# A change to a kernel

A Trainium2 kernel in raw Bass. Each change is traced through the code before it is run; then its result is given, and at the end why.

## The inputs

From the reference program:

~~~python
D_MODEL = 1024
BATCH = 1
SEQ = 512
DEPTH = 2
ATTN_HEAD_DIM = 64
ATTN_HEADS = D_MODEL // 128
ATTN_KV_HEADS = ATTN_HEADS // 4
ROPE_DIM = ATTN_HEAD_DIM // 4
ROPE_THETA = 500000.0
WINDOW = 128
ATTN_BLOCK = 128
MLSTM_HEAD_DIM = 128
MLSTM_HEADS = D_MODEL // 256
MLSTM_CHUNK = 64
CONV_WIDTH = 4
N_EXPERTS = 16
N_GROUPS = 4
EXPERTS_PER_GROUP = N_EXPERTS // N_GROUPS
TOP_K = 2
D_FF_EXPERT = D_MODEL // 2
MOE_BLOCK = 256
EPS = 1e-6
ATTN_Q_W = ATTN_HEADS * ATTN_HEAD_DIM
ATTN_KV_W = ATTN_KV_HEADS * ATTN_HEAD_DIM
MLSTM_W = MLSTM_HEADS * MLSTM_HEAD_DIM
IN_WIDTHS = (ATTN_Q_W, ATTN_KV_W, ATTN_KV_W, 2 * MLSTM_W, MLSTM_W, MLSTM_HEADS, MLSTM_HEADS, MLSTM_W, D_MODEL, D_MODEL)
D_IN = ATTN_Q_W + 2 * ATTN_KV_W + 4 * MLSTM_W + 2 * MLSTM_HEADS + 2 * D_MODEL
kernel_name = "hybrid_swa_mlstm_grouped_moe_trunk"
~~~

The reference program's inputs, by name, type and shape:

~~~text
x: float32 [1, 512, 1024]
c: float32 [1, 1024]
positions: int32 [1, 512]
ada_w: float32 [2, 1024, 6144]
ada_b: float32 [2, 6144]
norm_mix_w: float32 [2, 1024]
norm_ffn_w: float32 [2, 1024]
w_in: float32 [2, 1024, 4872]
b_igate: float32 [2, 4]
b_fgate: float32 [2, 4]
q_norm_w: float32 [2, 64]
k_norm_w: float32 [2, 64]
sinks: float32 [2, 8]
conv_w: float32 [2, 4, 1024]
conv_b: float32 [2, 1024]
mlstm_norm_w: float32 [2, 512]
w_attn_up: float32 [2, 512, 1024]
w_mlstm_up: float32 [2, 512, 1024]
w_out: float32 [2, 1024, 1024]
router_w: float32 [1024, 16]
router_bias: float32 [16]
w_gate: float32 [2, 16, 1024, 512]
w_up: float32 [2, 16, 1024, 512]
w_down: float32 [2, 16, 512, 1024]
~~~

## The kernel

This version passes the check below. Parts that the changes do not touch are left out, as marked.

~~~python
from contextlib import ExitStack
import numpy as np
import concourse.bass as bass
from concourse import mybir
ALU = mybir.AluOpType
ACT = mybir.ActivationFunctionType
F32 = mybir.dt.float32
BF16 = mybir.dt.bfloat16
I32 = mybir.dt.int32
U32 = mybir.dt.uint32
AX = mybir.AxisListType
P = 128
# ... lines 13 to 15 left out
MB = 64
RING = 6
BUF = 3
HEAD_ADA = 4
STREAM = [(0, c) for c in range(HEAD_ADA, 12)] + [(1, c) for c in range(HEAD_ADA)]
N_OWN = 8
ADA_AT = {("mqk", 3): 0, ("mqk", 5): 1, ("mqk", 7): 2, ("mv", 1): 3, ("mv", 3): 4, ("mo", 1): 5, ("mo", 3): 6,
          ("ya", 1): 7, ("yb", 1): 8, ("yb", 3): 9, ("yb", 5): 10, ("yb", 7): 11}
# ... lines 24 to 30 stand in the diff
    for m in range(8):
        o += [("mqk", m)]
# ... lines 33 to 55 left out
def trunk(nc, x, c, positions, ada_w, ada_b, norm_mix_w, norm_ffn_w, w_in, b_igate, b_fgate,
          q_norm_w, k_norm_w, sinks, conv_w, conv_b, mlstm_norm_w, w_attn_up, w_mlstm_up, w_out,
          router_w, router_bias, w_gate, w_up, w_down, out):
    _, S, D = x.shape
    DEPTH = ada_w.shape[0]
    NT = S // P
    KD = D // P
# ... lines 63 to 67 left out
    HM = b_igate.shape[1]
    DM = 128
    E = router_w.shape[1]
    NG = 4
    EG = E // NG
# ... lines 73 to 79 left out
    GI = group_order(NT, HM, HM)
# ... lines 81 to 83 left out
    with ExitStack() as ctx:
        def sb(name, shape, dt=F32):
            return ctx.enter_context(nc.sbuf_tensor(name, shape, dt))
        ring = sb("weight_ring", [P, RING, 4096])
        xs = sb("x_tokens", [P, NT, D])
        regA = sb("regA", [P, NT * D])
        hT = sb("h_features", [P, KD, S])
        regB = sb("regB", [P, 6 * S])
        regP = sb("regP", [P, 2 * 2 * 512])
# ... lines 93 to 95 left out
        xn = regA[:, :].rearrange("p (i d) -> p i d", i=NT)
# ... lines 97 to 110 left out
        prm = regP[:, 1024:1024 + P]
        crow = regP[0:KD, 1024 + P:1024 + 2 * P]
        rt = regP[:, 0:1024]
# ... lines 114 to 129 left out
        yb = mflat[:, 3072:3584]
        zeros = vaug[:, :, :, :].rearrange("p a b c -> p (a b c)")[:, 0:D]
        rows4 = mflat[0:HM, D:D + 6 * S].rearrange("p (r t) -> p r t", r=6)
        yg = [hT[:, :, :].rearrange("p a b -> p (a b)").rearrange("p (i d) -> p i d", i=NT), xn]
# ... lines 134 to 145 left out
        ident = sb("ident", [P, P])
# ... lines 147 to 161 left out
        pc = sb("param_cols", [P, P])
        modc = sb("mod_cols", [P, 48])
        modn = sb("next_mod_cols", [P, 16])
        A1 = sb("scale1", [P, KD])
# ... lines 166 to 168 left out
        g2bc = sb("g2_rows", [P, 512])
# ... lines 170 to 183 left out
        Mb = sb("assigned_bf16", [P, NT, E], BF16)
        slot_u = sb("slot_index", [P, 2, NT], U32)
        wsel = sb("gate_weights", [P, 2, NT])
        tabs = sb("block_tables", [1, 64], I32)
        ps = [ctx.enter_context(nc.psum_tensor(f"bank{b}", [P, 512], F32)) for b in range(8)]
# ... lines 189 to 219 stand in the diff
        xn_ready, qk_ready, qk_sq = lsem("xn_ready"), lsem("qk_ready"), lsem("qk_sq")
        s_ready, s_read, m_ready, e_ready, p_norm, pt_ready, pt_evac, o_ready, o_evac = (lsem(n) for n in (
            "s_ready", "s_read", "m_ready", "e_ready", "p_norm", "pt_ready", "pt_evac", "o_ready", "o_evac"))
        rows_ready = lsem("rows_ready")
        gates_f, stack_zero = lsem("gates_f"), lsem("stack_zero")
        ma_ready, ma_act, w_ready, mb_ready, ic_ready, c_upd, hm_ready = (lsem(n) for n in (
# ... lines 226 to 236 stand in the diff
            return ap[bass.ds(l, 1)]
# ... lines 238 to 245 left out
        def item(l, name):
            if name in COLS:
                c0, w = COLS[name]
                return slot(name, 8, w), cols8(w_in, l, c0, w)
            if name in ("wo0", "wo1"):
                r = 512 * int(name[2])
                return slot(name, 4, D), lay(w_out, l)[:, r:r + 512, :].rearrange("a (k p) n -> p (a k) n", p=P)
            return slot(name, 4, D), cols8({"ya": w_attn_up, "yb": w_mlstm_up}[name], l, 0, D)
        def of(w, l, e):
            return w.rearrange("l e (k p) f -> (l e) p k f", p=P)[bass.ds(l * E + e, 1)].rearrange("a p k f -> p (a k) f")
        def blocks_through(eng, e):
# ... lines 257 to 271 stand in the diff
        def wait_head(eng, sem, t, each, k):
            if isinstance(t, int):
# ... lines 274 to 288 stand in the diff
            def params(l):
                def rows(dst, src):
                    sp.dma_start(dst, src).then_inc(params_in, 16)
# ... lines 292 to 307 left out
            with nc.allow_non_contiguous_dma(reason="positions by token"):
                sp.dma_start(rt[:, 0:NT].bitcast(I32), positions.rearrange("a (i p) -> p (a i)", p=P)).then_inc(const_in, 16)
# ... lines 310 to 318 stand in the diff
            params(0)
            sp.dma_start(xs[:, :, :], x.rearrange("a (i p) d -> p (a i) d", p=P)).then_inc(x_in, 16)
# ... lines 321 to 334 stand in the diff
                    if n:
                        sp.wait_ge(mid_ready, n)
                    sp.dma_start(ada_w8[:, 1:KD, :], src[:, 1:KD, :]).then_inc(ada_in, 16)
# ... lines 338 to 348 stand in the diff
                load_ada(0)
                with sp.If(l == 0):
                    sp.wait_ge(zeroed, 3)
# ... lines 352 to 376 stand in the diff
                    sp.dma_start(up_w[p], of(w_up, l, e)).then_inc(w_gu[p], 16)
                def load_expert(p, e):
                    wait_reg(sp, gu_ready, blocks_through(sp, e - BUF))
                    load_gate(p, e)
                    load_up(p, e)
# ... lines 382 to 389 stand in the diff
                load_gate(1, 1)
                load_ada(11)
                sp.wait_ge(mid_ready, len(STREAM))
                sp.dma_start(xs[:, :, :], xsave.rearrange("(i p) d -> p i d", p=P)).then_inc(x_back, 16)
# ... lines 394 to 400 left out
                sp.wait_ge(pj_ready, GI[("rl", 0)] + 1)
# ... lines 402 to 407 stand in the diff
                for e in range(E // BUF * BUF, E):
# ... lines 409 to 423 stand in the diff
            po = nc.gpsimd
# ... lines 425 to 457 left out
            def power(n, dst, src):
                pool.wait_ge(pow_ask, n)
                w = src.shape[1]
                po.tensor_tensor(dst, src, nhalf[:, 0:w], ALU.pow).then_inc(pow_done, 1)
            def head_power(t):
                for i in range(NT):
# ... lines 464 to 471 stand in the diff
                for i in range(NT):
                    power(5 + i, fin[:, 8:12], fin[:, 4:8])
                for j in range(KD):
                    pool.wait_ge(tb_sum, j + 1)
                    po.tensor_tensor(merged[:, j, :], merged[:, j, :], tb[:, j % 2, :], ALU.add).then_inc(merged_ready, 1)
# ... lines 477 to 487 left out
                through(pool, "wo", 2 * NT - 1)
# ... lines 489 to 501 stand in the diff
                with pool.Fori(1, E // BUF) as i:
                    for p in range(BUF):
# ... lines 504 to 517 stand in the diff
            act.wait_ge(dve_const, 1)
            ac.activation(sinr[:, :, :].rearrange("p i f -> p (i f)"), rt[:, 64:96], ACT.Sin).then_inc(act_const, 1)
            ac.activation(cosr[:, :, :].rearrange("p i f -> p (i f)"), rt[:, 96:128], ACT.Sin).then_inc(act_const, 1)
            act.wait_ge(c_cols, 1)
# ... lines 522 to 531 left out
            def head_rows(t):
                for j in range(HEAD_ADA):
                    wait_head(act, head_sum, t, HEAD_ADA, j + 1)
                    if j >= 2:
                        wait_head(act, head_bc, t, HEAD_ADA, j - 1)
# ... lines 537 to 554 stand in the diff
                    ac.activation(small[:, 512:640], bank[:, 0:128], ACT.Square).then_inc(free, 1)
                bank, free = ready(act, "gates")
                act.wait_ge(head_bc, HEAD_ADA)
# ... lines 558 to 586 left out
                def att_exp(u):
                    n, g = u // HKV, u % HKV
                    lo = 0 if n else P
                    act.wait_ge(m_ready, u + 1)
                    a = att[:, u % 2, :]
                    for h in range(4):
                        ac.activation(prob[:, u % 2, h, lo:256], prob[:, u % 2, h, lo:256], ACT.Exp,
                                      bias=a[:, 4 + h:5 + h], accum_out=a[:, 8 + h:9 + h])
# ... lines 595 to 652 left out
                def m_act_b(u):
                    c_, h = u // HM, u % HM
                    act.wait_ge(mb_ready, u + 1)
                    if c_ > 0:
                        if u >= HM + 2:
                            act.wait_ge(c_upd, u - 1)
                        ac.activation(icb[:, u % 2, :], ps[4 + u % 2][:, 256:256 + DM + 1], ACT.Copy,
                                      scale=colR[:, c_, 1, h:h + 1]).then_inc(ic_ready, 1)
# ... lines 661 to 680 left out
                for k in range(1, KD, 2):
                    bank, free = ready(act, "h2T", k)
                    ac.activation(hT[:, k, :], bank[:, :], ACT.Identity, scale=A2[:, k:k + 1],
                                  bias=modc[:, 24 + k:25 + k]).then_inc(free, 1)
# ... lines 685 to 687 left out
                bank, free = ready(act, "lg")
# ... lines 689 to 694 stand in the diff
                        last = ac.activation(xT[:, k, :], ps[2][:, MB * k:MB * k + MB], ACT.Identity,
                                             scale=A2[:, k:k + 1], bias=modc[:, 24 + k:25 + k])
                    last.then_inc(xt_evac_a, 1)
# ... lines 698 to 733 left out
                wait_reg(act, xg_in[0], ((nb + 4) // 2) * 16)
# ... lines 735 to 741 stand in the diff
            pe.wait_ge(const_in, 16 * 4)
            pe.wait_ge(pool_const, 2)
            te.transpose(ps[2][:, 0:KD], crow, ident[0:KD, 0:KD]).then_inc(c_cols, 1)
            pe.wait_ge(act_const, 3)
            pe.wait_ge(dve_const, 3)
            def column_sums(bank, rows):
                for q in range(4):
                    ins = te.matmul(bank[:, q:q + 1], rows[:, P * q:P * q + P], ones[:, 0:1], start=True, stop=True)
# ... lines 750 to 756 stand in the diff
                        pe.wait_ge(head_in[j], 16)
# ... lines 758 to 763 left out
                        ins.then_inc(head_sum, 1)
# ... lines 765 to 775 stand in the diff
                        pe.wait_ge(pj_free[g % 2], g // 2)
                    return pj[g % 2]
                def mod_sum(n):
                    pe.wait_ge(mid_ready, n + 1)
                    bank = take("ada", n)
                    if STREAM[n][1] in (4, 5, 10, 11):
                        ins = te.matmul(bank[:, :], ones[:, :], sum_buf(n), start=True, stop=True)
# ... lines 783 to 799 stand in the diff
                        ins = te.matmul(bank[:, 0:w], hT[:, k, P * i:P * i + P], wv[:, k, :], start=(k == 0), stop=(k == KD - 1))
# ... lines 801 to 815 stand in the diff
                    g = k % 4
                    ins = te.matmul(bank[32 * g:32 * g + 32, :], wgz[:, k, :], hT[:, k, :], start=(k < 4), stop=(k >= 4))
                ins.then_inc(pj_ready, 1)
                def qk_transposes(i):
                    pe.wait_ge(qk_ready, i + 1)
                    for name, c0, n in (("qT", 0, 4), ("kT", 4, 2)):
# ... lines 822 to 824 left out
                        ins.then_inc(pj_ready, 1)
# ... lines 826 to 832 stand in the diff
                    if u >= 1:
# ... lines 834 to 950 left out
                pe.wait_ge(merged_ready, 8)
# ... lines 952 to 959 stand in the diff
                                            slot(f"wo{k // 4}", 4, D)[:, k % 4, 512 * h:512 * h + 512], start=(k == 0), stop=(k == KD - 1))
                        ins.then_inc(pj_ready, 1)
# ... lines 962 to 987 left out
                for j in range(NT):
                    ins = te.matmul(bank[:, E * NT:E * NT + E], onesb[:, :], Mb[:, j, :], start=(j == 0), stop=(j == NT - 1))
# ... lines 990 to 995 stand in the diff
                        ins = te.transpose(ps[(2, 6)[k % 2]][:, MB * k:MB * k + MB], xg[p][:, P * k:P * k + P],
                                           ident[MB * p:MB * p + MB, MB * p:MB * p + MB])
                    ins.then_inc(xt_ready, 1)
# ... lines 999 to 1051 left out
                pe.wait_ge(ht_evac, nb)
                pe.wait_ge(y_taken, nb)
                last = (E - 1) % BUF
                wait_reg(pe, w_dn[last], (l + 1) * (HELD[last] * DN[last]))
# ... lines 1056 to 1062 stand in the diff
            cstep = [0]
            def clink(ins):
# ... lines 1065 to 1103 left out
            def hlink(ins):
                hn[0] += 1
                ins.then_inc(head_step, 1)
                dve.wait_ge(head_step, hn[0])
            def head_norm(t, i):
                wait_head(dve, head_sq, t, NT, i + 1)
                hlink(ve.tensor_scalar(ss[:, i:i + 1], ss[:, i:i + 1], 1.0 / D, EPS, ALU.mult, ALU.add))
# ... lines 1111 to 1117 stand in the diff
                ve.sem_inc(mod_ready, 1)
# ... lines 1119 to 1130 stand in the diff
                    n[0] += 1
                    ins.then_inc(dve_step, 1)
                    dve.wait_ge(dve_step, n[0])
# ... lines 1134 to 1137 left out
                def mod_chunk(n):
# ... lines 1139 to 1142 left out
                    elif j in (4, 5):
                        h = j - 4
# ... lines 1145 to 1151 stand in the diff
                    ve.sem_inc(free, 1)
                    if j == 9:
                        link(ve.tensor_tensor(modc[:, 24:40], modc[:, 24:40], pc[:, 84:100], ALU.add))
                        link(ve.scalar_tensor_tensor(A2[:, :], modc[:, 32:40], 1.0, pc[:, 8:16], ALU.add, ALU.mult))
                def sum_ada(n):
# ... lines 1157 to 1160 left out
                        link(ve.scalar_tensor_tensor(acc, ada_w8[:, k, :], cz[:, k, 0:1], acc, ALU.mult, ALU.add))
                    ve.sem_inc(mid_ready, 1)
# ... lines 1163 to 1171 stand in the diff
                    dve.wait_ge(pj_free[g % 2], g // 2 + 1)
                    dve.wait_ge(pj_free[1 - g % 2], (g - 1) // 2 + 1)
# ... lines 1174 to 1210 left out
                def att_max(u):
                    nb_, g = u // HKV, u % HKV
                    lo = 0 if nb_ else P
# ... lines 1214 to 1311 left out
                def m_state(u):
# ... lines 1313 to 1320 left out
                    kv = ps[6 + u % 2][:, 0:DM + 1]
# ... lines 1322 to 1327 left out
                def m_finish(c_):
# ... lines 1329 to 1339 left out
                    mo = mo_t[:, c_, :].rearrange("p (h n) -> p h n", h=HM)
# ... lines 1341 to 1365 left out
                for j in range(8):
# ... lines 1367 to 1370 left out
                    ve.sem_inc(free, 1)
                    ve.sem_inc(tb_sum, 1)
                    if ("yb", j) in ADA_AT:
                        mod_chunk(ADA_AT["yb", j])
                    if j % 2 == 0:
                        sum_ada(N_OWN + j // 2)
                dve.wait_ge(x_back, 16)
                for i in range(NT):
                    for h in range(2):
                        bank, free = ready(dve, "wo", 2 * i + h)
                        link(ve.scalar_tensor_tensor(regP[:, 0:512], bank[:, :], 0.5, g1bc[:, 512 * h:512 * h + 512], ALU.mult, ALU.mult))
                        ve.sem_inc(free, 1)
                        link(ve.tensor_tensor(xs[:, i, 512 * h:512 * h + 512], xs[:, i, 512 * h:512 * h + 512], regP[:, 0:512], ALU.add))
                    ve.sem_inc(x_upd, 1)
# ... lines 1385 to 1394 left out
                s_, sel = r(0, 64), r(64, 64)
# ... lines 1396 to 1422 left out
                og, tmp, red, ing, o1, o2 = r(256, 16), r(272, 16), r(288, 4), r(292, 16), r(308, 16), r(324, 16)
                first_max(og, gs, tmp, red)
                big = r(340, 64)
                link(ve.tensor_tensor(big.rearrange("p (g j) -> p g j", j=EG), v4, og.unsqueeze(2).to_broadcast([P, NT * NG, EG]), ALU.mult))
                link(ve.tensor_reduce(ing.rearrange("p (i j) -> p i j", j=EG), big.rearrange("p (i g j) -> p i j g", g=NG, j=EG), AX.X, ALU.add))
# ... lines 1428 to 1448 stand in the diff
                link(ve.tensor_copy(cnt, bank[:, 0:80]))
                link(ve.tensor_tensor(cmp.rearrange("p (e k) -> p e k", k=7), cnt[:, 64:80].unsqueeze(2).to_broadcast([P, E, 7]),
                                      thr[:, :].unsqueeze(1).to_broadcast([P, E, 7]), ALU.is_gt))
                link(ve.tensor_reduce(nbk, cmp.rearrange("p (e k) -> p e k", k=7), AX.X, ALU.add))
# ... lines 1453 to 1474 stand in the diff
                    for k in range(1, KD, 2):
                        last = ve.tensor_scalar(xT[:, k, :], ps[6][:, MB * k:MB * k + MB], A2[:, k:k + 1], modc[:, 24 + k:25 + k], ALU.mult, ALU.add)
                    last.then_inc(xt_evac_d, 1)
# ... lines 1478 to 1483 stand in the diff
                ve.tensor_tensor(hx, ps[3][64:P, :], hsil[64:P, :], ALU.mult).then_inc(hx_ready, 1)
                dve.wait_ge(xt_ready, 2)
                xt_dve()
                with dve.Fori(0, nb1) as b:
# ... lines 1488 to 1492 left out
                    dve.wait_ge(y_ready, b + 1)
                    dve.wait_ge(y_out, b * 32 + 32)
                    y_row()
# ... lines 1496 to 1521 stand in the diff
        "q_norm_w", "k_norm_w", "sinks", "conv_w", "conv_b", "mlstm_norm_w", "w_attn_up", "w_mlstm_up",
        "w_out", "router_w", "router_bias", "w_gate", "w_up", "w_down"]
def kernel(**inputs):
# ... lines 1525 to 1528 left out
    for name in _INS:
        a = np.ascontiguousarray(inputs[name])
        arrays[f"in_{name}_dram"] = a
        args.append(nc.dram_tensor(f"in_{name}_dram", a.shape, mybir.dt.from_np(a.dtype), kind="ExternalInput").ap())
    args.append(nc.dram_tensor("out_0_dram", inputs["x"].shape, F32, kind="ExternalOutput").ap())
# ... lines 1534 to 1536 left out
~~~

## The check

Each version is built for the chip and then run in the instruction-level simulator with its race detector on. The run must end, and the outputs must be finite and agree with the reference within bounds. A version can fail by a data race, a semaphore race, a deadlock, NaN or inf, wrong values, a read of memory that it has not written, or a refusal by the build. The simulator fills memory that was never written with NaN and refuses most reads of bytes that still belong to an earlier tile.

## Change 1, to the kernel above

~~~diff
--- before.py
+++ after.py
@@ -24,7 +24,7 @@
 def group_order(NT, NH, HM):
     def sums(name, i):
         return [("ada", ADA_AT[name, i])] if (name, i) in ADA_AT else []
-    o = [("h1T", k) for k in range(8)]
+    o = []
     for i in range(NT):
         o += [("q", i), ("kv", i)]
     o += [("gates", 0)]
@@ -189,31 +189,36 @@
         pj = ps[0:2]
         att_s = [ps[2], ps[3]]
         att_t = [ps[4], ps[5]]
-        cleared = []
+        mix_sems, moe_sems = [], []
         def lsem(name):
             s = ctx.enter_context(nc.semaphore(name))
-            cleared.append(s)
+            mix_sems.append(s)
+            return s
+        def esem(name):
+            s = ctx.enter_context(nc.semaphore(name))
+            moe_sems.append(s)
             return s
         def gsem(name):
             return ctx.enter_context(nc.semaphore(name))
         const_in, pool_const, dve_const, act_const = (gsem(n) for n in (
             "const_in", "pool_const", "dve_const", "act_const"))
-        zeroed, rows_zeroed, c_cols, x_in, meet_a, meet_b = (gsem(n) for n in (
-            "zeroed", "rows_zeroed", "c_cols", "x_in", "meet_a", "meet_b"))
+        zeroed, rows_zeroed, c_cols, x_in = (gsem(n) for n in ("zeroed", "rows_zeroed", "c_cols", "x_in"))
+        mix_done, mix_cleared, moe_done, moe_cleared = (gsem(n) for n in ("mix_done", "mix_cleared", "moe_done", "moe_cleared"))
         params_in, scattered = gsem("params_in"), gsem("scattered")
         head_in = [gsem(f"head_in{n}") for n in range(HEAD_ADA)]
         head_sum, head_row, head_bc, head_read, param_cols, mod_ready = (gsem(n) for n in (
             "head_sum", "head_row", "head_bc", "head_read", "param_cols", "mod_ready"))
         head_sq, head_ask, head_pow, head_xn, head_step = (gsem(n) for n in (
             "head_sq", "head_ask", "head_pow", "head_xn", "head_step"))
-        yg_in = [gsem(f"yg_in{i}") for i in range(NT)]
+        yg_in = [[gsem(f"yg_in{k}_{i}") for i in range(NT)] for k in range(2)]
         w_dn = [gsem(f"w_down{p}") for p in range(BUF)]
         HELD = [len(range(p, E, BUF)) for p in range(BUF)]
-        early_in = {n: gsem(f"{n}_in") for n in ("q", "kv", "mqk0")}
-        item_in = {n: lsem(f"{n}_in") for n in ("mqk1", "mv", "mo", "ga0", "ga1", "ya", "yb", "gb0", "gb1", "wo0", "wo1")}
+        item_in = {n: lsem(f"{n}_in") for n in ("q", "kv", "mqk0", "mqk1", "mv", "mo", "ga0", "ga1", "ya", "yb",
+                                                "gb0", "gb1", "wo0", "wo1")}
         x_kept = gsem("x_kept_out")
         ada_in, x_back = lsem("ada_in"), lsem("x_back")
-        xg_in, y_out = [lsem("xg_in0"), lsem("xg_in1")], lsem("y_out")
+        xg_in, y_out = [esem("xg_in0"), esem("xg_in1")], esem("y_out")
+        g2_in, h1_ready, h1_low, h1_high = (lsem(n) for n in ("g2_in", "h1_ready", "h1_low", "h1_high"))
         pj_ready, mid_ready = lsem("pj_ready"), lsem("mid_ready")
         pj_free = [lsem("pj_free0"), lsem("pj_free1")]
         dve_step, pow_ask, pow_done = (lsem(n) for n in ("dve_step", "pow_ask", "pow_done"))
@@ -226,11 +231,11 @@
             "ma_ready", "ma_act", "w_ready", "mb_ready", "ic_ready", "c_upd", "hm_ready"))
         tb_sum, merged_ready, x_upd, ffn_sq = (lsem(n) for n in ("tb_sum", "merged_ready", "x_upd", "ffn_sq"))
         conv_in, conv_z, conv_t = lsem("conv_in"), lsem("conv_z"), lsem("conv_t")
-        routed, tables, combined = lsem("routed"), lsem("tables"), lsem("combined")
+        routed, tables, combined = lsem("routed"), lsem("tables"), esem("combined")
         xt_ready, xt_evac_a, xt_evac_d, gu_ready, sil_ready, hx_ready, ht_ready, ht_evac, y_ready, y_taken = (
-            lsem(n) for n in ("xt_ready", "xt_evac_a", "xt_evac_d", "gu_ready", "sil_ready", "hx_ready",
+            esem(n) for n in ("xt_ready", "xt_evac_a", "xt_evac_d", "gu_ready", "sil_ready", "hx_ready",
                               "ht_ready", "ht_evac", "y_ready", "y_taken"))
-        w_gu = [lsem(f"w_gate_up{p}") for p in range(BUF)]
+        w_gu = [esem(f"w_gate_up{p}") for p in range(BUF)]
         DN = (16, 32, 16)
         out_done, passed = gsem("out_done"), gsem("passed")
         def lay(ap, l):
@@ -257,15 +262,14 @@
             return eng.value_load(tabs[0:1, bass.ds(e + 32, 1)], min_val=1, max_val=MAXB)
         def through(eng, name, i):
             eng.wait_ge(pj_ready, GI[(name, i)] + 1)
-        def arrived(eng, l, name):
-            if name in early_in:
-                wait_reg(eng, early_in[name], l * 16 + 16)
-            else:
-                eng.wait_ge(item_in[name], 16)
+        def arrived(eng, name):
+            eng.wait_ge(item_in[name], 16)
         def ready(eng, name, i=0):
             g = GI[(name, i)]
             eng.wait_ge(pj_ready, g + 1)
             return pj[g % 2], pj_free[g % 2]
+        def h1_bank(i, half):
+            return ps[4 + 2 * (i % 2) + half]
         def wait_reg(eng, sem, value):
             eng.wait_ge(sem, value)
             eng.sem_inc(passed, 1)
@@ -274,15 +278,11 @@
                 eng.wait_ge(sem, t * each + k)
             else:
                 wait_reg(eng, sem, t * each + k)
-        def layer_end(eng, l, mine):
-            eng.sem_inc(meet_a, 1)
-            wait_reg(eng, meet_a, l * 5 + 5)
-            for s in mine:
-                eng.sem_clear(s)
-            eng.sem_inc(meet_b, 1)
-            wait_reg(eng, meet_b, l * 5 + 5)
-        def share(n):
-            return cleared[n::5]
+        def start_layer(eng, l):
+            wait_reg(eng, mix_cleared, l + 1)
+        def start_experts(eng, l):
+            eng.sem_inc(mix_done, 1)
+            wait_reg(eng, moe_cleared, l + 1)
         block = ctx.enter_context(nc.Block())
         @block.sync
         def _(sp):
@@ -310,9 +310,9 @@
             sp.dma_start(rbias[:, :], router_bias.rearrange("(a e) -> a e", a=1).to_broadcast([P, E])).then_inc(const_in, 16)
             def load_head(j):
                 sp.dma_start(head_w[j], cols8(ada_w, 0, 512 * j, 512)).then_inc(head_in[j], 16)
-            def load_early(l, name):
+            def load(l, name):
                 dst, src = item(l, name)
-                sp.dma_start(dst, src).then_inc(early_in[name], 16)
+                sp.dma_start(dst, src).then_inc(item_in[name], 16)
             load_head(0)
             sp.wait_ge(zeroed, 2)
             sp.dma_start(rwz[:, :, 0:E], router_w.rearrange("(k p) e -> p k e", p=P)).then_inc(const_in, 16)
@@ -321,14 +321,15 @@
             for j in range(1, HEAD_ADA):
                 load_head(j)
             for name in ("q", "kv", "mqk0"):
-                load_early(0, name)
+                load(0, name)
+            sp.wait_ge(head_sum, HEAD_ADA)
+            for name in ("mqk1", "mv", "mo"):
+                load(0, name)
+            sp.sem_inc(mix_cleared, 1)
             with sp.Fori(0, DEPTH) as l:
                 nxt = nc.s_assert_within(l + 1, 1, DEPTH - 1, skip_runtime_bounds_check_because="used where l < DEPTH - 1 only")
-                sp.dma_start(g2bc[0:64, :], lay(ada_b, l)[:, 5 * D:5 * D + 512].to_broadcast([64, 512])).then_inc(y_out, 16)
-                sp.dma_start(g2bc[64:P, :], lay(ada_b, l)[:, 5 * D + 512:6 * D].to_broadcast([64, 512])).then_inc(y_out, 16)
-                def load(name):
-                    dst, src = item(l, name)
-                    sp.dma_start(dst, src).then_inc(item_in[name], 16)
+                sp.dma_start(g2bc[0:64, :], lay(ada_b, l)[:, 5 * D:5 * D + 512].to_broadcast([64, 512])).then_inc(g2_in, 16)
+                sp.dma_start(g2bc[64:P, :], lay(ada_b, l)[:, 5 * D + 512:6 * D].to_broadcast([64, 512])).then_inc(g2_in, 16)
                 def load_ada(n):
                     ahead, c_ = STREAM[n]
                     src = cols8(ada_w, DEPTH - 1 if ahead else l, 512 * c_, 512)
@@ -338,11 +339,6 @@
                     if 1 <= n <= N_OWN:
                         through(sp, "ada", n - 1)
                     sp.dma_start(ada_w8[:, 0:1, :], src[:, 0:1, :]).then_inc(ada_in, 16)
-                with sp.If(l == 0):
-                    sp.wait_ge(head_sum, HEAD_ADA)
-                load("mqk1")
-                load("mv")
-                load("mo")
                 wait_reg(sp, head_xn, l * NT + NT)
                 sp.dma_start(xsave.rearrange("(i p) d -> p i d", p=P), xs[:, :, :]).then_inc(x_kept, 16)
                 wait_reg(sp, x_kept, l * 16 + 16)
@@ -352,25 +348,29 @@
                     sp.dma_start(xd.rearrange("(n p) d -> p n d", p=P),
                                  zeros.unsqueeze(1).to_broadcast([P, ROWS // P, D])).then_inc(rows_zeroed, 16)
                 through(sp, "q", NT - 1)
-                load("ga0")
+                load(l, "ga0")
+                wait_reg(sp, moe_done, l * 4 + 4)
+                for done in moe_sems:
+                    sp.sem_clear(done)
+                sp.sem_inc(moe_cleared, 1)
                 load_ada(1)
                 load_ada(2)
                 through(sp, "mqk", 7)
-                load("ga1")
+                load(l, "ga1")
                 load_ada(3)
                 load_ada(4)
                 through(sp, "mv", NT - 1)
-                load("ya")
+                load(l, "ya")
                 load_ada(5)
                 load_ada(6)
                 through(sp, "mo", NT - 1)
-                load("yb")
+                load(l, "yb")
                 load_ada(7)
                 load_ada(8)
                 through(sp, "ga", 3)
-                load("gb0")
+                load(l, "gb0")
                 through(sp, "ga", 7)
-                load("gb1")
+                load(l, "gb1")
                 def load_gate(p, e):
                     sp.dma_start(gate_w[p], of(w_gate, l, e)).then_inc(w_gu[p], 16)
                 def load_up(p, e):
@@ -382,8 +382,8 @@
                 through(sp, "ya", 7)
                 load_gate(0, 0)
                 through(sp, "hmT", NT - 1)
-                load("wo0")
-                load("wo1")
+                load(l, "wo0")
+                load(l, "wo1")
                 load_ada(9)
                 load_ada(10)
                 through(sp, "gb", 3)
@@ -402,6 +402,10 @@
                 load_gate(2, 2)
                 sp.wait_ge(xt_ready, 1)
                 load_up(2, 2)
+                wait_reg(sp, mix_done, l * 4 + 4)
+                for done in mix_sems:
+                    sp.sem_clear(done)
+                sp.sem_inc(mix_cleared, 1)
                 with sp.Fori(1, E // BUF) as i:
                     for p in range(BUF):
                         load_expert(p, i * BUF + p)
@@ -409,15 +413,19 @@
                     load_expert(e % BUF, e)
                 with sp.If(l < DEPTH - 1):
                     wait_reg(sp, gu_ready, blocks_through(sp, E - 3))
-                    load_early(nxt, "q")
-                    load_early(nxt, "kv")
+                    load(nxt, "q")
+                    load(nxt, "kv")
                     wait_reg(sp, y_ready, blocks_through(sp, E - 2))
-                    load_early(nxt, "mqk0")
+                    load(nxt, "mqk0")
+                    wait_reg(sp, gu_ready, blocks_through(sp, E - 1))
+                    load(nxt, "mqk1")
+                    load(nxt, "mv")
+                    wait_reg(sp, y_ready, blocks_through(sp, E - 1))
+                    load(nxt, "mo")
                 with sp.If(l == DEPTH - 1):
                     for i in range(NT):
                         sp.wait_ge(combined, i + 1)
                         sp.dma_start(out[0, P * i:P * i + P, :], xs[:, i, :]).then_inc(out_done, 16)
-                layer_end(sp, l, share(0))
             sp.wait_ge(out_done, 16 * NT)
         @block.gpsimd
         def _(pool):
@@ -464,8 +472,10 @@
                     wait_head(pool, head_ask, t, NT, i + 1)
                     po.tensor_tensor(rs[:, i:i + 1], ss[:, i:i + 1], nhalf[:, 0:1], ALU.pow).then_inc(head_pow, 1)
             head_power(0)
+            pool.sem_inc(moe_done, 1)
             with pool.Fori(0, DEPTH) as l:
-                pool.wait_ge(pj_ready, GI[("h1T", KD - 1)] + 1)
+                start_layer(pool, l)
+                pool.wait_ge(h1_ready, 2 * NT)
                 po.memset(rstack[:, :], 0.0).then_inc(stack_zero, 1)
                 for i in range(NT):
                     power(1 + i, rsq[:, 0:10], ssq[:, 0:10])
@@ -489,13 +499,14 @@
                 load_down(2, 2)
                 pool.wait_ge(xn_ready, NT)
                 pool.wait_ge(rows_zeroed, 16)
-                for k in range(2):
-                    pool.wait_ge(routed, 2 + k)
+                for k in (1, 0):
+                    pool.wait_ge(routed, 3 - k)
                     for i in range(NT):
                         po.indirect_dma_start(out=xd, out_offset=bass.IndirectOffsetOnAxis(ap=slot_u[:, k, i:i + 1], axis=0),
                                               in_=xn[:, i, :], in_offset=None).then_inc(scattered, 16)
                 pool.wait_ge(tables, 1)
                 nb = po.value_load(tabs[0:1, 47:48], min_val=E, max_val=MAXB)
+                start_experts(pool, l)
                 def next_down(p, e):
                     wait_reg(pool, y_ready, blocks_through(po, e - BUF))
                     load_down(p, e)
@@ -504,14 +515,14 @@
                         next_down(p, i * BUF + p)
                 for e in range(E // BUF * BUF, E):
                     next_down(e % BUF, e)
-                wait_reg(pool, y_out, nb * 32 + 32)
-                for i in range(NT):
-                    for k in range(2):
+                for k in range(2):
+                    wait_reg(pool, y_out, (nb if k else blocks_through(po, E - 2)) * 32 + 32)
+                    for i in range(NT):
                         po.indirect_dma_start(out=yg[k][:, i, :], out_offset=None, in_=xd,
-                                              in_offset=bass.IndirectOffsetOnAxis(ap=slot_u[:, k, i:i + 1], axis=0)).then_inc(yg_in[i], 16)
+                                              in_offset=bass.IndirectOffsetOnAxis(ap=slot_u[:, k, i:i + 1], axis=0)).then_inc(yg_in[k][i], 16)
                 with pool.If(l < DEPTH - 1):
                     head_power(l + 1)
-                layer_end(pool, l, share(1))
+                pool.sem_inc(moe_done, 1)
         @block.scalar
         def _(act):
             ac = nc.scalar
@@ -537,18 +548,27 @@
                     ac.activation(mrow[:, j % 2, :], pj[j % 2][:, :], ACT.Copy).then_inc(head_row, 1)
             head_norm(0, lambda i: act.wait_ge(x_in, 16))
             head_rows(0)
+            act.sem_inc(moe_done, 1)
             with act.Fori(0, DEPTH) as l:
+                start_layer(act, l)
                 wait_reg(act, mod_ready, l + 1)
-                for k in range(1, KD, 2):
-                    bank, free = ready(act, "h1T", k)
-                    ac.activation(hT[:, k, :], bank[:, :], ACT.Identity, scale=A1[:, k:k + 1],
-                                  bias=modc[:, k:k + 1]).then_inc(free, 1)
+                def h1_evac(i):
+                    act.wait_ge(h1_ready, 2 * i + 1)
+                    for k in range(4):
+                        ins = ac.activation(hT[:, k, P * i:P * i + P], h1_bank(i, 0)[:, P * k:P * k + P], ACT.Identity, scale=A1[:, k:k + 1],
+                                            bias=modc[:, k:k + 1])
+                    ins.then_inc(h1_low, 1)
+                h1_evac(0)
+                h1_evac(1)
                 for i in range(NT):
                     bank, free = ready(act, "q", i)
                     ac.activation(qk_rows[:, i, 0:512], bank[:, :], ACT.Copy)
                     if i >= 1:
                         act.wait_ge(qk_sq, i)
                     ac.activation(small[:, 0:512], bank[:, :], ACT.Square).then_inc(free, 1)
+                    if i == 0:
+                        h1_evac(2)
+                        h1_evac(3)
                     bank, free = ready(act, "kv", i)
                     ac.activation(qk_rows[:, i, 512:640], bank[:, 0:128], ACT.Copy)
                     ac.activation(v_rows[:, i, :], bank[:, 128:256], ACT.Copy)
@@ -689,6 +709,7 @@
                 ac.activation(rt[:, 0:64], bank[:, 0:64], ACT.Exp, scale=-1.0).then_inc(free, 1)
                 act.wait_ge(tables, 1)
                 nb = ac.value_load(tabs[0:1, 47:48], min_val=E, max_val=MAXB)
+                start_experts(act, l)
                 nb1 = ac.value_load(tabs[0:1, 48:49], min_val=E - 1, max_val=MAXB - 1)
                 def xt_act():
                     for k in range(0, KD, 2):
@@ -735,7 +756,7 @@
                 wait_reg(act, xg_in[1], ((nb + 3) // 2) * 16)
                 with act.If(l < DEPTH - 1):
                     head_norm(l + 1, lambda i: act.wait_ge(combined, i + 1))
-                layer_end(act, l, share(2))
+                act.sem_inc(moe_done, 1)
         @block.tensor
         def _(pe):
             te = nc.tensor
@@ -750,7 +771,7 @@
                 return ins
             def param_columns(t):
                 wait_head(pe, params_in, t, 14 * 16, 14 * 16)
-                te.transpose(ps[4][:, 0:P], prm[:, :], ident[:, :]).then_inc(param_cols, 1)
+                te.transpose(ps[2][:, 0:P], prm[:, :], ident[:, :]).then_inc(param_cols, 1)
             def head_mods():
                 for j in range(HEAD_ADA + 1):
                     if j < HEAD_ADA:
@@ -765,11 +786,14 @@
                     if j >= 1:
                         pe.wait_ge(head_row, j)
                         if j >= 3:
-                            pe.wait_ge(head_read, j - 2)
+                            pe.wait_ge(head_read, j - 1)
                         column_sums(ps[2 + (j - 1) % 2], mrow[:, (j - 1) % 2, :]).then_inc(head_bc, 1)
             param_columns(0)
+            pe.wait_ge(head_read, 1)
             head_mods()
+            pe.sem_inc(moe_done, 1)
             with pe.Fori(0, DEPTH) as l:
+                start_layer(pe, l)
                 def take(name, i=0):
                     g = GI[(name, i)]
                     if g >= 2:
@@ -783,17 +807,17 @@
                     else:
                         ins = column_sums(bank, sum_buf(n))
                     ins.then_inc(pj_ready, 1)
-                wait_reg(pe, head_xn, l * NT + NT)
-                for k in range(KD):
-                    bank = take("h1T", k)
-                    for i in range(NT):
-                        ins = te.transpose(bank[:, P * i:P * i + P], xn[:, i, P * k:P * k + P], ident[:, :])
-                    ins.then_inc(pj_ready, 1)
-                g = GI[("h1T", KD - 1)]
-                pe.wait_ge(pj_free[g % 2], g // 2 + 1)
-                pe.wait_ge(pj_free[1 - g % 2], (g - 1) // 2 + 1)
+                def h1_transposes(i):
+                    wait_reg(pe, head_xn, l * NT + i + 1)
+                    if i >= 2:
+                        pe.wait_ge(h1_low, i - 1)
+                        pe.wait_ge(h1_high, i - 1)
+                    for k in range(KD):
+                        ins = te.transpose(h1_bank(i, k // 4)[:, P * (k % 4):P * (k % 4) + P], xn[:, i, P * k:P * k + P], ident[:, :])
+                        if k % 4 == 3:
+                            ins.then_inc(h1_ready, 1)
                 def token_group(name, i, w):
-                    arrived(pe, l, name)
+                    arrived(pe, name)
                     bank = take(name, i)
                     wv = slot(name, 8, w)
                     for k in range(KD):
@@ -801,15 +825,22 @@
                     ins.then_inc(pj_ready, 1)
                 def feature_group(name, m, rhs, kn, w):
                     part = name if w == D else f"{name}{m // (w // P)}"
-                    arrived(pe, l, part)
+                    arrived(pe, part)
                     bank = take(name, m)
                     wv = slot(part, kn, w)
                     c0 = P * (m % (w // P))
                     for k in range(kn):
                         ins = te.matmul(bank[:, :], wv[:, k, c0:c0 + P], rhs[:, k, :], start=(k == 0), stop=(k == kn - 1))
                     ins.then_inc(pj_ready, 1)
-                for i in range(NT):
+                h1_transposes(0)
+                h1_transposes(1)
+                for i in range(NT):
+                    pe.wait_ge(h1_low, i + 1)
+                    pe.wait_ge(h1_high, i + 1)
                     token_group("q", i, 512)
+                    if i == 0:
+                        h1_transposes(2)
+                        h1_transposes(3)
                     token_group("kv", i, 256)
                 bank = take("gates")
                 for k in range(KD):
@@ -826,7 +857,7 @@
                 def att_scores(u):
                     n, g = u // HKV, u % HKV
                     if u == 0:
-                        pe.wait_ge(head_read, HEAD_ADA)
+                        pe.wait_ge(head_read, HEAD_ADA + 1)
                     gi = GI[("kT", n)]
                     pe.wait_ge(pj_free[gi % 2], gi // 2 + 1)
                     pe.wait_ge(pj_free[(gi - 1) % 2], (gi - 1) // 2 + 1)
@@ -952,8 +983,8 @@
                 for i in range(NT):
                     for h in range(2):
                         if h == 0 and i == 0:
-                            arrived(pe, l, "wo0")
-                            arrived(pe, l, "wo1")
+                            arrived(pe, "wo0")
+                            arrived(pe, "wo1")
                         bank = take("wo", 2 * i + h)
                         for k in range(KD):
                             ins = te.matmul(bank[:, :], merged[:, k, P * i:P * i + P],
@@ -990,6 +1021,7 @@
                 ins.then_inc(pj_ready, 1)
                 pe.wait_ge(tables, 1)
                 nb = te.value_load(tabs[0:1, 47:48], min_val=E, max_val=MAXB)
+                start_experts(pe, l)
                 nb1 = te.value_load(tabs[0:1, 48:49], min_val=E - 1, max_val=MAXB - 1)
                 def x_transposes(p):
                     for k in range(KD):
@@ -1056,7 +1088,7 @@
                 down(last)
                 with pe.If(l < DEPTH - 1):
                     param_columns(l + 1)
-                layer_end(pe, l, share(3))
+                pe.sem_inc(moe_done, 1)
         @block.vector
         def _(dve):
             ve = nc.vector
@@ -1111,7 +1143,7 @@
                 ve.sem_inc(head_ask, 1)
             def head_cols(t):
                 wait_head(dve, param_cols, t, 1, 1)
-                hlink(ve.tensor_copy(pc[:, :], ps[4][:, 0:P]))
+                hlink(ve.tensor_copy(pc[:, :], ps[2][:, 0:P]))
             def head_mod(raw):
                 hlink(ve.tensor_tensor(modc[:, 0:16], raw, pc[:, 60:76], ALU.add))
                 hlink(ve.scalar_tensor_tensor(A1[:, :], modc[:, 8:16], 1.0, pc[:, 0:8], ALU.add, ALU.mult))
@@ -1119,12 +1151,15 @@
             for i in range(NT):
                 head_norm(0, i)
             head_cols(0)
+            ve.sem_inc(head_read, 1)
             for j in range(HEAD_ADA):
                 dve.wait_ge(head_bc, j + 1)
                 hlink(ve.tensor_copy(modc[:, 4 * j:4 * j + 4], ps[2 + j % 2][:, 0:4]))
                 ve.sem_inc(head_read, 1)
             head_mod(modc[:, 0:16])
+            dve.sem_inc(moe_done, 1)
             with dve.Fori(0, DEPTH) as l:
+                start_layer(dve, l)
                 n = [0]
                 asks = [0]
                 def link(ins):
@@ -1145,7 +1180,7 @@
                         link(ve.tensor_tensor(g1bc[:, 512 * h:512 * h + 512], bank[:, :], g1bc[:, 512 * h:512 * h + 512], ALU.add))
                     elif j in (10, 11):
                         r = 64 * (j - 10)
-                        dve.wait_ge(y_out, 32)
+                        dve.wait_ge(g2_in, 32)
                         link(ve.tensor_tensor(g2bc[r:r + 64, :], bank[r:r + 64, :], g2bc[r:r + 64, :], ALU.add))
                     else:
                         link(ve.tensor_copy(modc[:, 4 * j:4 * j + 4], bank[:, 0:4]))
@@ -1163,9 +1198,12 @@
                 ve.memset(conv_u[:, :, 0:3], 0.0)
                 ve.tensor_scalar(wmc[:, :], pc[:, 56:60], 0.5, None, ALU.mult)
                 link(ve.tensor_scalar(wqk[:, 0, :], wqk[:, 0, :], HD ** -0.5, None, ALU.mult))
-                for k in range(0, KD, 2):
-                    bank, free = ready(dve, "h1T", k)
-                    ve.tensor_scalar(hT[:, k, :], bank[:, :], A1[:, k:k + 1], modc[:, k:k + 1], ALU.mult, ALU.add).then_inc(free, 1)
+                for i in range(NT):
+                    dve.wait_ge(h1_ready, 2 * i + 2)
+                    for k in range(4, KD):
+                        ins = ve.tensor_scalar(hT[:, k, P * i:P * i + P], h1_bank(i, 1)[:, P * (k - 4):P * (k - 4) + P], A1[:, k:k + 1], modc[:, k:k + 1],
+                                               ALU.mult, ALU.add)
+                    ins.then_inc(h1_high, 1)
                 nh = HQ + HKV
                 for i in range(NT):
                     g = GI[("kv", i)]
@@ -1428,21 +1466,15 @@
                 first_max(o1, ing, tmp, red)
                 link(ve.scalar_tensor_tensor(ing, o1, NEG, ing, ALU.mult, ALU.add))
                 first_max(o2, ing, tmp, red)
-                E1, E2 = r(404, 64), r(468, 64)
-                for Ek, ok in ((E1, o1), (E2, o2)):
-                    for i in range(NT):
-                        ins = ve.tensor_tensor(Ek[:, E * i:E * i + E].rearrange("p (g j) -> p g j", j=EG),
-                                               og[:, 4 * i:4 * i + 4].unsqueeze(2).to_broadcast([P, NG, EG]),
-                                               ok[:, 4 * i:4 * i + 4].unsqueeze(1).to_broadcast([P, NG, EG]), ALU.mult)
+                one, ms = r(404, 64), r(468, 64)
+                link(ve.tensor_tensor(o1, o1, o2, ALU.add))
+                for i in range(NT):
+                    ins = ve.tensor_tensor(one[:, E * i:E * i + E].rearrange("p (g j) -> p g j", j=EG),
+                                           og[:, 4 * i:4 * i + 4].unsqueeze(2).to_broadcast([P, NG, EG]),
+                                           o1[:, 4 * i:4 * i + 4].unsqueeze(1).to_broadcast([P, NG, EG]), ALU.mult)
                 link(ins)
-                link(ve.tensor_tensor(Mb[:, :, :].rearrange("p i e -> p (i e)"), E1, E2, ALU.add))
+                link(ve.tensor_copy(Mb[:, :, :].rearrange("p i e -> p (i e)"), one))
                 ve.sem_inc(routed, 1)
-                for k, Ek in enumerate((E1, E2)):
-                    link(ve.tensor_tensor(big, s_, Ek, ALU.mult))
-                    link(ve.tensor_reduce(wsel[:, k, :], big.rearrange("p (i e) -> p i e", e=E), AX.X, ALU.add))
-                link(ve.tensor_tensor(red, wsel[:, 0, :], wsel[:, 1, :], ALU.add))
-                link(ve.reciprocal(red, red))
-                link(ve.tensor_tensor(wsel[:, :, :], wsel[:, :, :], red.unsqueeze(1).to_broadcast([P, 2, NT]), ALU.mult))
                 bank, free = ready(dve, "rank")
                 cmp, nbk, cum, base = r(532, 112), r(644, 16), r(660, 16), r(676, 16)
                 cnt = r(692, 80)
@@ -1453,22 +1485,35 @@
                 link(ve.tensor_scalar(nbk, nbk, 1.0, None, ALU.add))
                 link(ve.tensor_tensor_scan(cum, ones[:, 0:E], nbk, 0.0, ALU.mult, ALU.add))
                 link(ve.tensor_tensor(base, cum, nbk, ALU.subtract))
-                link(ve.tensor_scalar(base, base, float(MB), None, ALU.mult))
+                link(ve.tensor_scalar(base, base, float(MB), 1.0, ALU.mult, ALU.add))
                 link(ve.tensor_tensor(cnt[:, 0:64].rearrange("p (i e) -> p i e", e=E), cnt[:, 0:64].rearrange("p (i e) -> p i e", e=E),
                                       base.unsqueeze(1).to_broadcast([P, NT, E]), ALU.add))
-                for k, Ek in enumerate((E1, E2)):
-                    link(ve.tensor_tensor(big, cnt[:, 0:64], Ek, ALU.mult))
-                    link(ve.tensor_reduce(red, big.rearrange("p (i e) -> p i e", e=E), AX.X, ALU.add))
-                    link(ve.tensor_copy(slot_u[:, k, :], red))
-                    ve.sem_inc(routed, 1)
-                tb32 = rt[0:1, 0:512]
+                by_token = lambda a: a.rearrange("p (i e) -> p i e", e=E)
+                lo, hi = r(776, 4), r(772, 4)
+                link(ve.tensor_tensor(ms, cnt[:, 0:64], one, ALU.mult))
+                link(ve.tensor_reduce(hi, by_token(ms), AX.X, ALU.max))
+                link(ve.tensor_scalar(slot_u[:, 1, :], hi, 1.0, None, ALU.subtract))
+                ve.sem_inc(routed, 1)
+                link(ve.tensor_reduce(lo, by_token(ms), AX.X, ALU.add))
+                link(ve.tensor_tensor(lo, lo, hi, ALU.subtract))
+                link(ve.tensor_scalar(slot_u[:, 0, :], lo, 1.0, None, ALU.subtract))
+                ve.sem_inc(routed, 1)
+                tb32, first = regP[0:1, 1152:1664], regP[0:1, 1664:1696]
                 link(ve.tensor_tensor(tb32.rearrange("p (b e) -> p b e", e=E), cum[0:1, :].unsqueeze(1).to_broadcast([1, 32, E]),
                                       ioe[:, :].unsqueeze(2).to_broadcast([1, 32, E]), ALU.is_le))
-                link(ve.tensor_reduce(rt[0:1, 512:544], tb32.rearrange("p (b e) -> p b e", e=E), AX.X, ALU.add))
-                ve.tensor_copy(tabs[0:1, 0:32], rt[0:1, 512:544])
+                link(ve.tensor_reduce(first, tb32.rearrange("p (b e) -> p b e", e=E), AX.X, ALU.add))
+                ve.tensor_copy(tabs[0:1, 0:32], first)
                 ve.tensor_copy(tabs[0:1, 32:48], cum[0:1, :])
                 link(ve.tensor_scalar(tabs[0:1, 48:49], cum[0:1, E - 1:E], 1.0, None, ALU.subtract))
                 ve.sem_inc(tables, 1)
+                for k, at in enumerate((lo, hi)):
+                    link(ve.tensor_tensor(by_token(big), by_token(ms), at.unsqueeze(2).to_broadcast([P, NT, E]), ALU.is_equal))
+                    link(ve.tensor_tensor(big, big, s_, ALU.mult))
+                    link(ve.tensor_reduce(wsel[:, k, :], by_token(big), AX.X, ALU.add))
+                link(ve.tensor_tensor(red, wsel[:, 0, :], wsel[:, 1, :], ALU.add))
+                link(ve.reciprocal(red, red))
+                link(ve.tensor_tensor(wsel[:, :, :], wsel[:, :, :], red.unsqueeze(1).to_broadcast([P, 2, NT]), ALU.mult))
+                start_experts(dve, l)
                 nb = ve.value_load(tabs[0:1, 47:48], min_val=E, max_val=MAXB)
                 nb1 = ve.value_load(tabs[0:1, 48:49], min_val=E - 1, max_val=MAXB - 1)
                 def xt_dve():
@@ -1478,6 +1523,7 @@
                 def y_row():
                     ve.tensor_tensor(yb, ps[5][:, :], g2bc[:, :], ALU.mult).then_inc(y_taken, 1)
                 ve.sem_inc(y_taken, 1)
+                ve.sem_inc(y_out, 32)
                 dve.wait_ge(xt_ready, 1)
                 xt_dve()
                 dve.wait_ge(sil_ready, 1)
@@ -1496,26 +1542,30 @@
                 dve.wait_ge(y_ready, nb)
                 dve.wait_ge(y_out, nb * 32)
                 y_row()
-                def combine(i):
-                    dve.wait_ge(yg_in[i], l * 32 + 32)
-                    for k in range(2):
-                        hlink(ve.scalar_tensor_tensor(xs[:, i, :], yg[k][:, i, :], wsel[:, k, i:i + 1], xs[:, i, :], ALU.mult, ALU.add))
-                    ve.sem_inc(combined, 1)
+                def combine(k, i):
+                    dve.wait_ge(yg_in[k][i], l * 16 + 16)
+                    hlink(ve.scalar_tensor_tensor(xs[:, i, :], yg[k][:, i, :], wsel[:, k, i:i + 1], xs[:, i, :], ALU.mult, ALU.add))
                 ve.sem_clear(head_step)
                 with dve.If(l < DEPTH - 1):
                     hn[0] = 0
                     head_cols(l + 1)
                     head_mod(modn[:, :])
                     for i in range(NT):
-                        combine(i)
+                        combine(0, i)
+                    for i in range(NT):
+                        combine(1, i)
+                        ve.sem_inc(combined, 1)
                         if i:
                             head_norm(l + 1, i - 1)
                     head_norm(l + 1, NT - 1)
                 with dve.If(l == DEPTH - 1):
                     hn[0] = 0
                     for i in range(NT):
-                        combine(i)
-                layer_end(dve, l, share(4))
+                        combine(0, i)
+                    for i in range(NT):
+                        combine(1, i)
+                        ve.sem_inc(combined, 1)
+                dve.sem_inc(moe_done, 1)
 def program(nc, args):
     trunk(nc, *args)
 _INS = ["x", "c", "positions", "ada_w", "ada_b", "norm_mix_w", "norm_ffn_w", "w_in", "b_igate", "b_fgate",
~~~

### Trace

1. The diff, hunk by hunk.
 - `group_order`: the eight `("h1T", k)` groups leave the order, so every GI drops by 8.
 - Semaphores: `cleared` splits into `mix_sems` and `moe_sems`. `mix_done`, `mix_cleared`, `moe_done`, `moe_cleared`, `g2_in`, `h1_ready`, `h1_low` and `h1_high` are new. `yg_in` becomes 2 by NT, and `early_in` joins `item_in`.
 - Helpers: `h1_bank` gives banks 4 to 7. `layer_end` gives way to `start_layer` and `start_experts`.
 - SP: prologue loads, `g2bc` DMAs counted on `g2_in`, two clear points, next-layer loads of mqk1, mv and mo. The end-of-layer meeting goes.
 - Pool: scatter order (1, 0), and gather 0 starts after expert E-2.
 - ACT, PE, DVE: h1 by token through banks 4 to 7. Parameter columns move from ps[4] to ps[2].
 - DVE router: `one`, `ms`, `lo`, `hi`; `tb32` moves to regP 1152:1664; `wsel` is computed after `tables`; `combine(k, i)`.

2. Group parity. Eight groups leave, an even number, so g % 2 of each remaining group is kept. `("q", 0)` is g = 0 and `("kv", 0)` is g = 1, and neither waits on `pj_free`. In layer 0, ps[0:2] was read for `head_row`, and PE waits up to `head_row` 4 in `head_mods`. In layer 1, PE has waited on `head_xn`, which follows the combines. This closes.

3. h1 handshake. PE writes token 0 into banks 4 and 5, and token 1 into 6 and 7. `h1_ready` becomes 1, 2, 3, 4. ACT waits 2i+1 for the low bank and DVE waits 2i+2 for the high one. Token 2 reuses banks 4 and 5 after `h1_low` 1 and `h1_high` 1; token 3 waits for 2 and 2. ACT does tokens 0 and 1, then q 0, then tokens 2 and 3; PE does tokens 0 and 1, q 0, then 2 and 3. Can this lock? For token 3 PE needs `h1_low` 2, which ACT supplied before q 0, and `h1_high` 2, which DVE raises after `h1_ready` 4. It closes at `h1_evac(1)`.

4. Does anything overwrite xn before tokens 2 and 3 are transposed? ACT writes `qk_rows[:, 0, 0:512]` and `small` after q 0, while PE still reads `xn[:, 2]` and `xn[:, 3]`. The placement of `qk_rows` and `small` is left out, so no finding. Pool's memset of `rstack` waits `h1_ready` 8, after all the transposes.

5. ps[2] in the prologue. `param_columns(0)` now writes ps[2][:, 0:P], where the c transpose stood. PE waits `act_const` 3 first; two increments come from the Sin activations, and the third can only come after `act.wait_ge(c_cols, 1)`. The exact read is left out, so no fault is shown.
 DVE raises `head_read` to 1 after copying the parameters, and PE waits for 1 before `head_mods`. At j = 3, ps[2] is reused for sum 2: sum 0 has raised it to 2, and the wait is j - 1 = 2. At j = 4 it is 3. `att_scores` waits for 5. This closes.

6. Mixing clear. SP waits `mix_done` l*4+4, fed once by each of four engines in `start_experts`. The printed later waits use `moe_sems` or global semaphores. For layer 0, `mix_cleared` is 1 from the prologue; after SP's clear it is 2, which opens layer 1. The next q, kv and later loads are issued after the clear on the same SP stream. This closes.

7. Expert clear. The four prologues make `moe_done` 4. SP clears and raises `moe_cleared` to 1. In layer 1 the clear needs 8, after ACT has waited `combined` and both `xg_in` counts, and Pool has waited `y_out` nb*32+32. `ve.sem_inc(y_out, 32)` follows `start_experts`, replacing the 32 that the two g2 DMAs gave. Block b's `y_row` waits b*32+32, so at most one block's stores are outstanding. This closes.

8. Router. The two chosen slots plus 1 are the nonzero entries of `ms`; the maximum is `hi`, and sum minus maximum is `lo`. Bases rise with expert index, so `lo` belongs to the lower expert, at most E-2. `routed` goes 1, 2 (slot 1), 3 (slot 0), and Pool waits 2 then 3. `cnt` is 692:772, `hi` 772:776, `lo` 776:780, with no overlap. `s_` survives because `tb32` is outside `rt`. `wsel` 0 and 1 match `lo` and `hi`. Gather 0 needs only blocks through E-2. Whether hT or `rt` shares bytes with expert buffers is in left-out lines.

9. What did the removed `layer_end` order for SP? It made SP wait for all five engines before the next trip. The first instructions of that trip are:
 `sp.dma_start(g2bc[0:64, :], ...).then_inc(g2_in, 16)` and its partner for `g2bc[64:P, :]`.
 The readers of g2bc are `ve.tensor_tensor(yb, ps[5][:, :], g2bc[:, :], ALU.mult)` in `y_row`, once per block. Is the last read ordered before those writes?

10. SP's last waits in layer 0 are `wait_reg(sp, gu_ready, blocks_through(sp, E - 1))` and `wait_reg(sp, y_ready, blocks_through(sp, E - 1))`. `blocks_through` of 15 loads tabs[47], which is cum[15] = nb. So SP goes on once `y_ready` is nb, which PE produces when the last down product is complete. It then issues `load(nxt, "mo")`, skips the `l == DEPTH - 1` body, and begins trip l = 1 with both g2bc DMAs.
 DVE's last steps are `dve.wait_ge(y_ready, nb)`, `dve.wait_ge(y_out, nb * 32)`, `y_row()`. The same value nb releases both SP and DVE, and DVE may wait further for the previous block's stores.

11. Does another chain cover that last `y_row`? PE waits `y_taken` nb before the last down. DVE's initial increment is 1, so nb means nb - 1 finished rows; the last row would give nb + 1, and SP does not wait for that. `mod_ready`, `combined` and `head_xn` come after the row, but SP waits `head_xn` l*NT+NT only after issuing the g2bc DMAs, and `moe_done` later still. `g2_in` orders the DMA before the next DVE addition, not after the previous read. No chain exists.
 With sample nb = 20: `y_taken` 20 proves 19 rows, `y_ready` 20 releases SP, and row 20 reads 512 columns of g2bc on 128 partitions while SP's DMAs write the same bytes. The Trainium skill's overview says the engines run independently and are ordered only by semaphores. A DMA's latency does not supply an order.

12. Remaining places. hT as `yg[0]`: DVE performs all `combine(0, i)` before the first `combined` increment, and ACT writes hT only after its last `head_norm`, which needs `combined` 4. xn[:, i] is rewritten only after `combine(1, i)`. Both close. ps[2] in `param_columns(l + 1)` follows `ht_evac` nb, and the next scores follow `h1_high`, which DVE raises after `head_cols`.

13. Weighing. The aliases in steps 4 and 8 remain unseen. The g2bc conflict is shown in full by printed lines: it occurs at the 0 to 1 layer transition whatever the block count, and no deadlock or counting error is found before it. The forecast is that the race detector reports SP's g2bc DMA write against DVE's last `y_row` read.

Verdict before the run: it fails with a data race (chance of passing: 5 in 100).

### Result

The version failed with a data race.

~~~text
RaceCondition: Single-core race (core 0)
READ(g2_rows) without proper synchronization with prior op WRITE(g2_rows) that updates g2_in to 16, but this READ only waited on g2_in >= 0 since its last clear or decrement (32 increments before that are not counted). The prior op is SDMA packets on HWDGE queue of SP (qSPDynamicHW) engines 0,1,2,3,4,5,6,7,8,9,10,11,12,13,14,15 (#118 on engine 0).
Prior Instruction I-95 :  SP DMACopy out=[dt.float32@g2_rows_set:[[512, 64], [1, 512]], R64[SP_bcreg0_lo:SP_bcreg0_hi]] in=[dt.float32@in_ada_b_dram_set:R[SP_tmp_93][[0, 64], [1, 512]], R64[SP_bcreg0_lo:SP_bcreg0_hi]] queue=qSPDynamicHW mode=Copy oob_is_err=True cce_op=AluOpType.bypass single_packet=False ant_dge_precooked=False  update:S[g2_in]+=16
Current Instruction I-4663 : DVE TensorTensor wait:S[y_out]>=R[DVE_tmp_4660] out=[dt.float32@merged_features_set+3072:[[4096, 128], [1, 512]]] in=[dt.float32@bank5_set:[[512, 128], [1, 512]], dt.float32@g2_rows_set:[[512, 128], [1, 512]]] op=AluOpType.mult  update:S[y_taken]++1
~~~

## Trying a fix

Step 10 found this. I-95 is SP's `g2_rows` DMA of trip 1, taking `g2_in` to 16; the 32 uncounted increments are layer 0's pair, cleared since. I-4663 is the last `y_row` of layer 0. SP must wait for a signal behind it; `head_xn` supplies one.

~~~diff
--- before.py
+++ after.py
@@ -329,6 +329,4 @@
             with sp.Fori(0, DEPTH) as l:
                 nxt = nc.s_assert_within(l + 1, 1, DEPTH - 1, skip_runtime_bounds_check_because="used where l < DEPTH - 1 only")
-                sp.dma_start(g2bc[0:64, :], lay(ada_b, l)[:, 5 * D:5 * D + 512].to_broadcast([64, 512])).then_inc(g2_in, 16)
-                sp.dma_start(g2bc[64:P, :], lay(ada_b, l)[:, 5 * D + 512:6 * D].to_broadcast([64, 512])).then_inc(g2_in, 16)
                 def load_ada(n):
                     ahead, c_ = STREAM[n]
@@ -341,4 +339,6 @@
                     sp.dma_start(ada_w8[:, 0:1, :], src[:, 0:1, :]).then_inc(ada_in, 16)
                 wait_reg(sp, head_xn, l * NT + NT)
+                sp.dma_start(g2bc[0:64, :], lay(ada_b, l)[:, 5 * D:5 * D + 512].to_broadcast([64, 512])).then_inc(g2_in, 16)
+                sp.dma_start(g2bc[64:P, :], lay(ada_b, l)[:, 5 * D + 512:6 * D].to_broadcast([64, 512])).then_inc(g2_in, 16)
                 sp.dma_start(xsave.rearrange("(i p) d -> p i d", p=P), xs[:, :, :]).then_inc(x_kept, 16)
                 wait_reg(sp, x_kept, l * 16 + 16)
~~~

In trip 1 `head_xn` reaches 2 * NT only after the norms of layer 1, which need `combined`; DVE raises that behind its last `y_row`. Both DMAs then follow the read. The wait already stands there, so no count changes, and `g2_in` still reaches 32 for `mod_chunk`, whose columns 10 and 11 come later in the stream. The remaining risk is a second fault hidden behind this one, likely among expert buffers or router scratch whose placement is left out. Chance of passing: 70 in 100.

The patched version passed the check.

The run confirms that moving the two DMAs below the `head_xn` wait is enough for this check; the patched version was not run on a chip. The patch cures the fault and keeps the rest of the change. It gives up the overlap of layer 1's `g2bc` load with the combines and norms. That I-4663 is layer 0's last row is inferred, since the message names no trip. Of the router scratch that the forecast calls left out, `tb32` and `first` are printed with their place in `regP`; the definition of `r` is not.

## Why change 1 failed

The deciding rule, from the skill's overview and the message: engines are ordered only by semaphores, and a count that releases both a reader and a later writer does not order them.

The old kernel was protected by `layer_end`, which SP could not leave before DVE arrived.

A chip could scale the last block by the next layer's raw bias rows, so it is exposed too (not run).

The trace in hindsight. The forecast before the run was right, and steps 9 to 11 decided it. The result names the buffer, the writer and the reading instruction that step 13 forecast, though not the trip. Steps 4, 5 and 8 left buffer aliases and the exact `c_cols` read to omitted lines; the patched version's pass closes them for the check only, as the patch touches none of those lines. Step 9 names only `y_row` as a reader of g2bc; the addition in `mod_chunk` reads it too, earlier in DVE's order, so the last reader is still the one named. The trace named no second fault, and the run showed none.

To carry over. When a meeting of all engines is removed, take each write that it held back, such as a DMA at the top of the next trip, and find the wait, or chain of waits, that proves the earlier accesses to its destination finished; a count that merely releases such an access does not.
